# A change to a kernel

A Trainium2 kernel in raw Bass. Each change is traced through the code before it is run; then its result is given, and at the end why.

## The inputs

From the reference program:

~~~python
D_MODEL = 2048
BATCH = 1
SEQ = 256
DEPTH = 1
RET_HEADS = 8
RET_DK = 128
RET_DV = 256
RET_CHUNK = 128
POOL_WINDOWS = (2, 4, 8, 16)
POOL_GROUPS = len(POOL_WINDOWS)
POOL_DIM = 1024
POOL_GDIM = POOL_DIM // POOL_GROUPS
N_BRANCH = 2
PEER_HEADS = 8
PEER_NKEYS = 128
PEER_N_EXPERTS = PEER_NKEYS * PEER_NKEYS
PEER_DKEY = 256
PEER_DHALF = PEER_DKEY // 2
PEER_TOPK = 16
PEER_BLOCK = 128
ROPE_BASE = 10000.0
EPS = 1e-6
Q_DIM = RET_HEADS * RET_DK
V_DIM = RET_HEADS * RET_DV
SPLITS = (Q_DIM, Q_DIM, V_DIM, V_DIM, POOL_DIM, N_BRANCH * D_MODEL)
IN_COLS = sum(SPLITS)
kernel_name = "hybrid_retention_pool_peer_block"
_drawn_inputs = setup_inputs
def setup_inputs(seed: int = 0) -> dict:
    key = jax.random.key(seed)
    ks = jax.random.split(key, 16)
    f32 = jnp.float32
    nrm = lambda k, shape, scale: jax.random.normal(k, shape, f32) * scale
    return {
        "x": nrm(ks[0], (BATCH, SEQ, D_MODEL), 1.0),
        "norm1_w": 1.0 + nrm(ks[1], (DEPTH, D_MODEL), 0.02),
        "w_in": nrm(ks[2], (DEPTH, D_MODEL, IN_COLS), D_MODEL ** -0.5),
        "w_ret_o": nrm(ks[3], (DEPTH, V_DIM, D_MODEL), V_DIM ** -0.5),
        "w_pool_lin": nrm(ks[4], (DEPTH, POOL_GROUPS, POOL_GDIM, POOL_GDIM), POOL_GDIM ** -0.5),
        "pool_scale": 1.0 + nrm(ks[5], (DEPTH, POOL_DIM), 0.1),
        "w_pool_o": nrm(ks[6], (DEPTH, POOL_DIM, D_MODEL), POOL_DIM ** -0.5),
        "w_out": nrm(ks[7], (DEPTH, D_MODEL, D_MODEL), D_MODEL ** -0.5),
        "norm2_w": 1.0 + nrm(ks[8], (DEPTH, D_MODEL), 0.02),
        "peer_w_q": nrm(ks[9], (DEPTH, D_MODEL, PEER_HEADS * PEER_DKEY), D_MODEL ** -0.5),
        "peer_sub_keys": nrm(ks[10], (DEPTH, 2, PEER_NKEYS, PEER_DHALF), PEER_DHALF ** -0.5),
        "peer_u": nrm(ks[11], (DEPTH, PEER_N_EXPERTS, D_MODEL), D_MODEL ** -0.5),
        "peer_v": nrm(ks[12], (DEPTH, PEER_N_EXPERTS, D_MODEL), 0.5),
        "final_norm_w": 1.0 + nrm(ks[13], (D_MODEL,), 0.02),
    }
def setup_inputs(seed=0):
    import zlib
    import numpy as np
    out = dict(_drawn_inputs(seed))
    spreads = {}
    factors = {}
    for name, (base, spread) in spreads.items():
        noise = np.random.default_rng([zlib.crc32(name.encode()), seed]).standard_normal(out[name].shape)
        drawn = base * np.exp(spread * noise) if base else spread * noise
        out[name] = __import__('jax').numpy.asarray(drawn.astype(out[name].dtype))
    for name, factor in factors.items():
        out[name] = (out[name] * factor).astype(out[name].dtype)
    return out
~~~

## The kernel

This version passes the check below. Parts that the changes do not touch are left out, as marked.

~~~python
from contextlib import ExitStack
import numpy as np
import concourse.bass as bass
from concourse import mybir
F32 = mybir.dt.float32
F32R = mybir.dt.float32r
U32 = mybir.dt.uint32
ALU = mybir.AluOpType
ACT = mybir.ActivationFunctionType
AX_X = mybir.AxisListType.X
P = 128
D = 2048
SEQ = 256
NB = SEQ // P
KC = D // P
HEADS, DK, DV = 8, 128, 256
Q_DIM, V_DIM = HEADS * DK, HEADS * DV
POOL_WINDOWS = (2, 4, 8, 16)
POOL_GROUPS, POOL_DIM = len(POOL_WINDOWS), 1024
POOL_GDIM = POOL_DIM // POOL_GROUPS
POOL_KC = POOL_DIM // P
PEER_HEADS, NKEYS, TOPK = 8, 128, 16
# ... lines 23 to 25 left out
SLAB = 1024
HALF = 512
BANKS = NB * (SLAB // HALF)
# ... lines 29 to 32 left out
MIX_COLS = GATE0
MIX_SLABS = MIX_COLS // SLAB
GATE_SLABS = 2 * D // SLAB
D_SLABS = D // SLAB
# ... lines 37 to 40 left out
S_OUT = S_POOL + D_SLABS
S_Q = S_OUT + D_SLABS
S_END = S_Q + D_SLABS
def first_tile(slab):
    short = min(max(slab - S_POOL, 0), D_SLABS)
# ... lines 46 to 62 stand in the diff
    ang = np.arange(SEQ, dtype=np.float32)[:, None] * inv_freq[None, :]
    rope = np.stack([np.cos(ang), np.sin(ang)], 1).astype(np.float32)
    log_g = np.log(1.0 - 2.0 ** (-5.0 - np.arange(HEADS, dtype=np.float64)))
# ... lines 66 to 68 left out
    mask = decay.astype(np.float32)
    band = np.zeros((NB, P, POOL_GROUPS, SEQ), np.float32)
# ... lines 71 to 75 left out
    band = np.ascontiguousarray(band.transpose(1, 2, 0, 3))
    return {
        "rope": rope,
# ... lines 79 to 85 stand in the diff
        def sb(name, shape, dt=F32):
# ... lines 87 to 109 stand in the diff
        norm_b = sb("norm_b", [P, 2 * HEADS])
        norm_c = sb("norm_c", [P, 2 * HEADS])
        top_val = sb("top_val", [P, 2, TOPK])
        top_idx = sb("top_idx", [P, 2, TOPK], U32)
        best = sb("best", [P, TOPK])
        best_pos = sb("best_pos", [P, TOPK], U32)
# ... lines 116 to 150 stand in the diff
        x_landed = sem("x_landed")
        norm1_landed = sem("norm1_landed")
        const_landed = sem("const_landed")
        norm2_landed = sem("norm2_landed")
        final_landed = sem("final_landed")
        tile_landed = [sem(f"tile_landed{s}") for s in range(W_RING)]
        tile_hi = sem("tile_hi")
        tile_lo = sem("tile_lo")
        split_free = sem("split_free")
        bank_full = sem("bank_full")
        bank_free = sem("bank_free")
# ... lines 162 to 164 left out
        rows_ready = sem("rows_ready")
# ... lines 166 to 188 left out
        q_turned = sem("q_turned")
        q_hi = sem("q_hi")
        q_lo = sem("q_lo")
# ... lines 192 to 224 stand in the diff
            def __init__(self, eng, semaphore, base=0, apart=None):
                self.eng, self.sem, self.base, self.n, self.apart = eng, semaphore, base, 0, apart
            def __call__(self, ins):
                self.n += 1
                ins.then_inc(self.sem, 1)
                self.eng.wait_ge(self.sem, self.base + self.n)
                if self.apart is not None:
                    self.eng.sem_inc(self.apart, 1)
        block = ctx.enter_context(nc.Block())
        @block.sync
        def _(sp):
            sp.dma_start(x_sb[:, :, :], a["x"].rearrange("(t p) d -> p t d", p=P)).then_inc(x_landed, 16)
            sp.dma_start(norm1, a["norm1_w"].rearrange("(o d) -> o d", o=1).to_broadcast([P, D])).then_inc(norm1_landed, 16)
            def slab_tiles(w, col, t0, kc):
                for k in range(kc):
                    if not (isinstance(t0, int) and t0 + k < W_RING):
                        sp.wait_ge(tile_lo, t0 + (k + 1 - W_RING))
                    sp.dma_start(w_raw[:, k % W_RING, :], w[k * P:(k + 1) * P, bass.ds(col, SLAB)])\
                        .then_inc(tile_landed[k % W_RING], 16)
            sp.dma_start(ident[:, :], a["ident"]).then_inc(x_landed, 16)
            slab_tiles(a["w_in"], 0, 0, KC)
            for dst, src in const_loads:
                sp.dma_start(dst, src).then_inc(const_landed, 16)
# ... lines 248 to 251 left out
            sp.wait_ge(lin_full, POOL_GROUPS)
            sp.dma_start(norm2, a["norm2_w"].rearrange("(o d) -> o d", o=1).to_broadcast([P, D])).then_inc(norm2_landed, 16)
            with sp.Fori(0, D_SLABS) as j:
                slab_tiles(a["w_pool_o"], j * SLAB, first_tile(S_POOL) + j * POOL_KC, POOL_KC)
            with sp.Fori(0, D_SLABS) as j:
# ... lines 257 to 264 stand in the diff
            sp.wait_ge(stored, 16 * NB)
# ... lines 266 to 272 stand in the diff
                    pe.wait_ge(tile_lo, t0 + k + 1)
                    for t in range(NB):
                        for h in range(2):
                            b = 2 * t + h
                            if k == 0:
                                pe.wait_ge(bank_free, 4 * s + b + 1)
# ... lines 279 to 355 left out
            pe.wait_ge(lin_lo, POOL_GROUPS)
# ... lines 357 to 366 left out
            turn(3, h2, lambda f: [(rows_ready, 2 + (f // 2) % 2 + 1)])
            pe.wait_ge(turned_lo, 32)
            pe.wait_ge(keys_split, 1)
# ... lines 370 to 382 stand in the diff
                    for c in range(8):
                        o = misc[:, 2 * t + c // 4, (c % 4) * P:(c % 4 + 1) * P]
                        lh, ll = pact_hi[:, c, t * P:(t + 1) * P], pact_lo[:, c, t * P:(t + 1) * P]
                        rh, rl = keys_hi[:, c % 2, :], keys_lo[:, c % 2, :]
                        pe.matmul(o, lh, rh, start=True, stop=False)
# ... lines 388 to 419 stand in the diff
                    r = k % W_RING
                    act.wait_ge(split_free, t0 + k + 1)
                    act.wait_ge(tile_landed[r], landed(t0, k))
                    act.activation(w_hi[:, r, :], w_raw[:, r, :], ACT.Copy).then_inc(tile_hi, 1)
            def landed(t0, k):
                return t0 * (16 // W_RING) + 16 * (k // W_RING + 1)
            def turned_high(stage):
                for f in range(8):
# ... lines 428 to 431 left out
                    act.activation(act_hi[:, c:c + 4, t * P:(t + 1) * P],
                                   misc[:, f % 4, :].rearrange("p (c t) -> p c t", c=4), ACT.Copy).then_inc(turned_hi, 1)
            def squares(n0):
                for t in range(NB):
                    step(act.activation(junk, x_sb[:, t, :], ACT.Square, accum_out=norm_a[:, t:t + 1]))
                act.sem_inc(squares_done, 1)
                act.wait_ge(norm_step, n0)
                act.activation(norm_c[:, 0:NB], norm_b[:, 0:NB], ACT.Sqrt).then_inc(root_done, 1)
# ... lines 440 to 468 left out
            for f in range(POOL_GROUPS):
                act.wait_ge(lin_full, f + 1)
                for d in range(2):
                    m = act.activation(pact_hi[:, 2 * f + d, :], misc[:, f, d * SEQ:(d + 1) * SEQ], ACT.Copy,
                                       scale=pscale[:, 2 * f + d:2 * f + d + 1])
                m.then_inc(lin_hi, 1)
            for t in range(NB):
                act.activation(rows[:, t, G0:G0 + V_DIM], rows[:, t, G0:G0 + V_DIM], ACT.Silu).then_inc(silu_done, 1)
            act.wait_ge(norm_step, 2)
            act.activation(norm_c[:, :], norm_b[:, :], ACT.Sqrt).then_inc(root_done, 1)
            act.activation(keys_hi[:, :, :], keys_raw, ACT.Copy).then_inc(keys_hi_done, 1)
            for first, last in ((0, V0 // SLAB), (V0 // SLAB, GATE_SLABS)):
                if first:
                    act.wait_ge(ret_ready, NB)
                with act.Fori(first, last) as j:
                    tiles(j * KC + first_tile(S_GATE) + W_RING, KC)
                    for b in range(BANKS):
                        act.wait_ge(bank_full, 4 * j + (4 * S_GATE + b + 1))
                        act.activation(rows[:, b // 2, bass.ds(j * SLAB + (b % 2) * HALF, HALF)], bank[:, b, :],
                                       ACT.Sigmoid).then_inc(bank_free, 1)
# ... lines 489 to 496 left out
            act.wait_ge(bank_free, 4 * S_Q + BANKS)
            squares(3)
            turned_high(3)
# ... lines 500 to 506 stand in the diff
                    act.wait_ge(q_turned, 4 * j + f + 1)
                    act.activation(pact_hi[:, 4 * g:4 * g + 4, t * P:(t + 1) * P],
# ... lines 509 to 533 stand in the diff
                act.sem_inc(squares_done, 1)
            act.wait_ge(norm_step, 4)
# ... lines 536 to 542 stand in the diff
                    r = k % W_RING
                    dve.wait_ge(tile_hi, t0 + k + 1)
                    dve.tensor_tensor(w_lo[:, r, :], w_raw[:, r, :], w_hi[:, r, :].bitcast(F32), ALU.subtract)\
                        .then_inc(tile_lo, 1)
# ... lines 547 to 556 left out
            def inverse_root(n, width):
                dve.sem_inc(norm_step, 1)
# ... lines 559 to 593 left out
            dve.wait_ge(y_copied, HEADS)
# ... lines 595 to 603 left out
            for t in range(NB):
                for h in range(HEADS):
                    y = rows[:, t, V0 + h * DV:V0 + (h + 1) * DV]
# ... lines 607 to 613 stand in the diff
            with dve.Fori(0, GATE_SLABS) as j:
                tiles(j * KC + first_tile(S_GATE) + W_RING, KC)
            turned_low(1)
            with dve.Fori(0, D_SLABS) as j:
                tiles(j * KC + first_tile(S_RET) + W_RING, KC)
                for b in range(BANKS):
                    dve.wait_ge(bank_full, 4 * j + (4 * S_RET + b + 1))
                    g = rows[:, b // 2, bass.ds(j * SLAB + (b % 2) * HALF, HALF)]
                    dve.tensor_tensor(g, g, bank[:, b, :], ALU.mult).then_inc(bank_free, 1)
            with dve.Fori(0, D_SLABS) as j:
                tiles(j * POOL_KC + first_tile(S_POOL) + W_RING, POOL_KC)
                for b in range(BANKS):
                    dve.wait_ge(bank_full, 4 * j + (4 * S_POOL + b + 1))
                    g = rows[:, b // 2, bass.ds(j * SLAB + (D + (b % 2) * HALF), HALF)]
                    dve.tensor_tensor(g, g, bank[:, b, :], ALU.mult).then_inc(bank_free, 1)
            turned_low(2)
            with dve.Fori(0, D_SLABS) as j:
                tiles(j * KC + first_tile(S_OUT) + W_RING, KC)
                for b in range(BANKS):
                    dve.wait_ge(bank_full, 4 * j + (4 * S_OUT + b + 1))
                    g = x_sb[:, b // 2, bass.ds(j * SLAB + (b % 2) * HALF, HALF)]
                    dve.tensor_tensor(g, g, bank[:, b, :], ALU.add).then_inc(bank_free, 1)
# ... lines 636 to 638 left out
            for t in range(NB):
                dve.scalar_tensor_tensor(h2[:, t, :], x_sb[:, t, :], norm_a[:, t:t + 1], norm2, ALU.mult, ALU.mult)\
                    .then_inc(rows_ready, 1)
            turned_low(3)
            def q_low(j):
                for f in range(4):
                    t, g = f // 2, f % 2
                    dve.wait_ge(q_hi, 4 * j + f + 1)
                    dve.tensor_tensor(pact_lo[:, 4 * g:4 * g + 4, t * P:(t + 1) * P],
                                      misc[:, f, :].rearrange("p (c t) -> p c t", c=4),
# ... lines 649 to 655 stand in the diff
                st(m)
                for src, val, pos in pairs:
                    dve.max_index(pos[:, 0:8], val[:, 0:8], src)
# ... lines 659 to 661 left out
                for (src, val, pos), w in zip(pairs, work):
                    m = dve.max(val[:, 8:16], w)
                st(m)
# ... lines 665 to 672 stand in the diff
                           [tmp_a[:, p * NKEYS:(p + 1) * NKEYS] for p in range(2)])
                grid = [P, TOPK, TOPK]
                cand = tmp_b[:, 0:TOPK * TOPK]
                st(dve.tensor_tensor(cand.rearrange("p (a b) -> p a b", a=TOPK),
                                     top_val[:, 0, :].unsqueeze(2).to_broadcast(grid),
                                     top_val[:, 1, :].unsqueeze(1).to_broadcast(grid), ALU.add))
                two_rounds(st, [(cand, best[:, :], best_pos[:, :])], [tmp_a[:, 0:TOPK * TOPK]])
                st(dve.tensor_scalar(gate[:, bass.ds(u, 1), :].rearrange("p u k -> p (u k)"), best[:, :], best[:, 0:1], None,
# ... lines 681 to 745 stand in the diff
            step = Steps(pool, pool_step)
            ta = rope_tmp[:, 0:SLAB].rearrange("p (c f) -> p c f", f=DK // 2)
            tb = rope_tmp[:, SLAB:2 * SLAB].rearrange("p (h c f) -> p h c f", c=2, f=DK // 2)
            pool.wait_ge(const_landed, CONSTS)
            for n in range(2):
                pool.wait_ge(bank_free, 4 * (n + 1) + 4)
                for t in range(NB):
# ... lines 753 to 763 left out
                    pool.sem_inc(rope_done, 1)
            pool.wait_ge(silu_done, NB)
# ... lines 766 to 769 left out
            for f in range(8):
                j, t, h = f // 4, (f // 2) % 2, f % 2
                col = j * SLAB + h * HALF
# ... lines 773 to 808 stand in the diff
    from concourse.bass_utils import run_bass_kernel_spmd
    host = {
# ... lines 811 to 827 left out
~~~

## The check

Each version is built for the chip and then run in the instruction-level simulator with its race detector on. The run must end, and the outputs must be finite and agree with the reference within bounds. A version can fail by a data race, a semaphore race, a deadlock, NaN or inf, wrong values, a read of memory that it has not written, or a refusal by the build. The simulator fills memory that was never written with NaN and refuses most reads of bytes that still belong to an earlier tile.

## Change 1, to the kernel above

~~~diff
--- before.py
+++ after.py
@@ -46,17 +46,12 @@
     return slab * KC - short * (KC - POOL_KC)
 TILES = first_tile(S_END)
 W_RING = 4
-GATHER_RING = 4
+U_RING = 4
+V_RING = 4
+E_RING = 4
+PICK_RING = 4
 UNITS = NB * PEER_HEADS
 HEADS_PER_SLAB = SLAB // (2 * NKEYS)
-QUARTER = HEADS_PER_SLAB
-A_MASK = NB * MIX_COLS
-A_BAND = A_MASK + HEADS * SEQ
-A_WLIN = A_BAND + POOL_GROUPS * NB * SEQ
-ARENA = A_WLIN + POOL_GROUPS * 2 * POOL_GDIM
-A_URING = NB * D
-A_VRING = A_URING + GATHER_RING * D
-assert A_VRING + GATHER_RING * D <= ARENA
 def constants():
     half = DK // 2
     inv_freq = (ROPE_BASE ** (-np.arange(half, dtype=np.float32) / half)).astype(np.float32)
@@ -79,7 +74,7 @@
         "mask": mask.reshape(P, -1),
         "band": band.reshape(P, -1),
         "ident": np.eye(P, dtype=np.float32),
-        "iota": np.tile(np.arange(TOPK, dtype=np.float32), (P, 1)),
+        "iota": np.tile(np.arange(NKEYS, dtype=np.float32), (P, 1)),
     }
 def build(nc, a, out):
     with ExitStack() as ctx:
@@ -87,23 +82,17 @@
             return ctx.enter_context(nc.sbuf_tensor(name, shape, dt))
         def sem(name):
             return ctx.enter_context(nc.semaphore(name))
-        act_hi = sb("act_hi", [P, KC, SEQ], F32R)
-        act_lo = sb("act_lo", [P, KC, SEQ], F32R)
-        pact_hi = sb("pact_hi", [P, POOL_KC, SEQ], F32R)
-        pact_lo = sb("pact_lo", [P, POOL_KC, SEQ], F32R)
-        w_hi = sb("w_hi", [P, W_RING, SLAB], F32R)
-        w_lo = sb("w_lo", [P, W_RING, SLAB], F32R)
-        w_raw = sb("w_raw", [P, W_RING, SLAB])
         x_sb = sb("x_sb", [P, NB, D])
-        arena = sb("arena", [P, ARENA])
         rope_gate = sb("rope_gate", [P, 256])
         ident = sb("ident_sb", [P, P])
-        iota = sb("iota_sb", [P, TOPK])
+        iota = sb("iota_sb", [P, NKEYS])
+        zeros = sb("zeros", [P, P])
         pscale = sb("pscale_sb", [P, POOL_KC])
+        final_w = sb("final_w", [P, D])
         keys_hi = sb("keys_hi", [P, 2, NKEYS], F32R)
         keys_lo = sb("keys_lo", [P, 2, NKEYS], F32R)
         qk_tmp = sb("qk_tmp", [P, 1024])
-        probs_diag = sb("probs_diag", [P, 768])
+        probs_picks = sb("probs_picks", [P, 1024])
         stat = sb("stat", [P, 2 * HEADS, 6])
         mean_var = sb("mean_var", [P, 2 * HEADS, 2])
         norm_a = sb("norm_a", [P, 2 * HEADS])
@@ -116,35 +105,56 @@
         pos_ab = sb("pos_ab", [P, 2, TOPK], U32)
         expert_ab = sb("expert_ab", [P, 2, TOPK])
         expert = sb("expert", [P, UNITS, TOPK], U32)
-        idx = sb("idx", [P, 3, TOPK], U32)
+        weight = sb("weight", [P, UNITS, TOPK])
+        idx_u = sb("idx_u", [P, 2, TOPK], U32)
+        idx_v = sb("idx_v", [P, 2, TOPK], U32)
         dots = sb("dots", [P, TOPK])
         gelu = sb("gelu", [P, TOPK])
         gate_sum = sb("gate_sum", [P, 2])
-        weight = sb("weight", [P, TOPK])
+        expert_f = sb("expert_f", [P, P])
+        pick_int = sb("pick_int", [P, 3, P], U32)
+        pick = sb("pick", [P, 3, P])
+        pick_now = sb("pick_now", [P, 3, TOPK])
         rope = rope_gate[:, :].rearrange("p (t c f) -> p t c f", t=NB, c=2)
         gate = rope_gate[:, :].rearrange("p (u k) -> p u k", u=UNITS)
         keys_raw = expert[:, :, :].bitcast(F32).rearrange("p u k -> p (u k)").rearrange("p (h k) -> p h k", h=2)
         qk_t = qk_tmp[:, :].rearrange("p (r n t) -> p r n t", r=2, n=4)
         tmp_a, tmp_b = qk_tmp[:, 0:512], qk_tmp[:, 512:768]
         key_score = qk_tmp[:, 768:1024]
-        probs = probs_diag[:, :].rearrange("p (r t) -> p r t", r=2)
-        diag = probs_diag[:, 0:4 * P].rearrange("p (r t) -> p r t", r=4)
-        zeros = probs_diag[:, 4 * P:5 * P]
-        rows = arena[:, 0:NB * MIX_COLS].rearrange("p (t c) -> p t c", t=NB)
-        mask = arena[:, A_MASK:A_BAND].rearrange("p (h c) -> p h c", h=HEADS)
-        band = arena[:, A_BAND:A_WLIN].rearrange("p (g s t) -> p g s t", g=POOL_GROUPS, s=NB)
-        w_lin = arena[:, A_WLIN:ARENA].rearrange("p (g c d) -> p g c d", g=POOL_GROUPS, c=2)
+        staged = qk_tmp[:, :].rearrange("p (r b t) -> p r b t", r=4, b=NB)
+        probs = probs_picks[:, 0:768].rearrange("p (r t) -> p r t", r=2)
+        onehot = probs_picks[:, :].rearrange("p (r c k) -> p r c k", r=PICK_RING, c=2)
+        with ExitStack() as lay:
+            def first(name, shape, dt=F32):
+                return lay.enter_context(nc.sbuf_tensor(name, shape, dt))
+            act_hi = first("act_hi", [P, KC, SEQ], F32R)
+            act_lo = first("act_lo", [P, KC, SEQ], F32R)
+            pact_hi = first("pact_hi", [P, POOL_KC, SEQ], F32R)
+            pact_lo = first("pact_lo", [P, POOL_KC, SEQ], F32R)
+            w_hi = first("w_hi", [P, W_RING, SLAB], F32R)
+            w_lo = first("w_lo", [P, W_RING, SLAB], F32R)
+            w_raw = first("w_raw", [P, W_RING, SLAB])
+            rows = first("rows", [P, NB, MIX_COLS])
+            w_lin = first("w_lin", [P, POOL_GROUPS, 2, POOL_GDIM])
+        with ExitStack() as lay:
+            lay.enter_context(nc.sbuf_tensor("under_tables", [P, 2 * KC * SEQ], F32))
+            mask = lay.enter_context(nc.sbuf_tensor("mask_sb", [P, HEADS, SEQ], F32))
+            band = lay.enter_context(nc.sbuf_tensor("band_sb", [P, POOL_GROUPS, NB, SEQ], F32))
+        with ExitStack() as lay:
+            lay.enter_context(nc.sbuf_tensor("under_u_ring", [P, 6 * KC * SEQ], F32))
+            u_ring = lay.enter_context(nc.sbuf_tensor("u_ring", [P, U_RING, D], F32))
+        spread = [sb(f"spread{b}", [P, NKEYS, P]) for b in range(NB)]
+        h2 = sb("h2", [P, NB, D])
+        v_room = sb("v_room", [P, V_RING, D // 2])
+        e_ring = h2[:, :, :].rearrange("p b (r c) -> p (b r) c", r=2)
+        v_ring = v_room[:, :, :]
         h_rows = rows[:, :, 0:D]
         norm1 = rows[:, 0, D:2 * D]
-        norm2 = arena[:, A_WLIN:A_WLIN + D]
-        h2 = arena[:, 0:NB * D].rearrange("p (t c) -> p t c", t=NB)
-        u_ring = arena[:, A_URING:A_VRING].rearrange("p (r c) -> p r c", r=GATHER_RING)
-        v_ring = arena[:, A_VRING:A_VRING + GATHER_RING * D].rearrange("p (r c) -> p r c", r=GATHER_RING)
-        junk = arena[:, A_URING:A_URING + D]
-        q_rows = (junk.rearrange("p (t c) -> p t c", t=NB), w_raw[:, 0:2, :])
+        norm2 = v_room[:, 2:4, :].rearrange("p r c -> p (r c)")
+        junk = v_room[:, 0:2, :].rearrange("p r c -> p (r c)")
+        q_rows = v_room[:, 0:2, :]
         pooled = rows[:, 0, 0:2 * SLAB].rearrange("p (k t) -> p k t", k=POOL_KC)
         rope_tmp = rows[:, 0, G0:G0 + 2 * SLAB]
-        final_w = w_raw[:, 2:4, :].rearrange("p r c -> p (r c)")
         bank = ctx.enter_context(nc.psum_tensor("bank", [P, BANKS, HALF], F32))
         misc = ctx.enter_context(nc.psum_tensor("misc", [P, 4, HALF], F32))
         scores_all = misc[:, :, :].rearrange("p b c -> p (b c)")
@@ -192,33 +202,41 @@
         key_scores = sem("key_scores")
         topk_done = sem("topk_done")
         exp_done = sem("exp_done")
-        u_landed = [sem(f"u_landed{s}") for s in range(GATHER_RING)]
-        v_landed = [sem(f"v_landed{s}") for s in range(GATHER_RING)]
+        u_landed = [sem(f"u_landed{s}") for s in range(U_RING)]
+        v_landed = [sem(f"v_landed{s}") for s in range(V_RING)]
+        e_landed = [sem(f"e_landed{s}") for s in range(E_RING)]
         u_free = sem("u_free")
         v_free = sem("v_free")
-        idx_copied = sem("idx_copied")
-        dots_ready = sem("dots_ready")
+        e_free = sem("e_free")
         gelu_ready = sem("gelu_ready")
-        weight_ready = sem("weight_ready")
-        diag_ready = sem("diag_ready")
+        block_weighted = sem("block_weighted")
+        picks_turned = sem("picks_turned")
+        picks_ready = sem("picks_ready")
+        onehot_ready = sem("onehot_ready")
+        onehot_free = sem("onehot_free")
+        spread_copied = sem("spread_copied")
+        staged_ready = sem("staged_ready")
         y_peer_full = sem("y_peer_full")
         zeros_ready = sem("zeros_ready")
         dve_step = sem("dve_step")
         act_step = sem("act_step")
         pool_step = sem("pool_step")
         final_ready = sem("final_ready")
+        pick_copied = sem("pick_copied")
+        idx_doubled = sem("idx_doubled")
         dve_passed = sem("dve_passed")
         pool_passed = sem("pool_passed")
         stored = sem("stored")
-        V_AHEAD = 2 * TOPK
+        AHEAD = TOPK
         const_loads = [
             (keys_raw, a["peer_sub_keys"].rearrange("d (p k) -> d p k", p=2)),
             (rope, a["rope"].rearrange("(t p) c f -> p t c f", p=P)),
             (iota[:, :], a["iota"]),
+            (final_w[:, :], a["final_norm_w"].rearrange("(o d) -> o d", o=1).to_broadcast([P, D])),
             (pscale[:, :], a["pool_scale"]),
-            (arena[:, A_MASK:A_BAND], a["mask"]),
-            (arena[:, A_BAND:A_WLIN], a["band"]),
-            (w_lin, a["w_pool_lin"].rearrange("g (c p) d -> p g c d", p=P)),
+            (mask[:, :, :], a["mask"].rearrange("p (h t) -> p h t", h=HEADS)),
+            (band[:, :, :, :], a["band"].rearrange("p (g s t) -> p g s t", g=POOL_GROUPS, s=NB)),
+            (w_lin[:, :, :, :], a["w_pool_lin"].rearrange("g (c p) d -> p g c d", p=P)),
         ]
         CONSTS = 16 * len(const_loads)
         class Steps:
@@ -257,8 +275,13 @@
                 slab_tiles(a["w_out"], j * SLAB, first_tile(S_OUT) + j * KC, KC)
             with sp.Fori(0, D_SLABS) as j:
                 slab_tiles(a["peer_w_q"], j * SLAB, first_tile(S_Q) + j * KC, KC)
-            sp.wait_ge(tile_lo, TILES)
-            sp.dma_start(final_w, a["final_norm_w"].rearrange("(o d) -> o d", o=1).to_broadcast([P, D])).then_inc(final_landed, 16)
+            lower = a["peer_v"].rearrange("(i j) d -> j i d", j=NKEYS)
+            sp.wait_ge(u_free, AHEAD + U_RING + UNITS * TOPK)
+            with sp.Fori(0, NKEYS // E_RING) as i:
+                for r in range(E_RING):
+                    sp.wait_ge(e_free, i * E_RING + r + 1)
+                    sp.dma_start(e_ring[:, r, :], lower[bass.ds(i * E_RING + r, 1), :, 0:D // 2].rearrange("o i d -> i (o d)"))\
+                        .then_inc(e_landed[r], 16)
             for b in range(NB):
                 sp.wait_ge(final_ready, b + 1)
                 sp.dma_start(out[b * P:(b + 1) * P, :], h2[:, b, :]).then_inc(stored, 16)
@@ -266,7 +289,8 @@
         @block.tensor
         def _(pe):
             pe.sem_inc(split_free, W_RING)
-            pe.sem_inc(v_free, GATHER_RING + V_AHEAD)
+            pe.sem_inc(e_free, E_RING)
+            pe.sem_inc(onehot_free, PICK_RING)
             def slab(s, t0, kc, hi, lo):
                 for k in range(kc):
                     r = k % W_RING
@@ -370,13 +394,13 @@
             for j in range(D_SLABS):
                 slab(S_Q + j, first_tile(S_Q + j), KC, act_hi, act_lo)
                 if j:
-                    pe.wait_ge(topk_done, 2 * QUARTER * j)
+                    pe.wait_ge(topk_done, 2 * HEADS_PER_SLAB * j)
                 for f in range(4):
                     t, g = f // 2, f % 2
                     pe.wait_ge(bank_free, 4 * (S_Q + j) + BANKS + f + 1)
                     for c in range(4):
                         m = pe.transpose(misc[:, f, c * P:(c + 1) * P],
-                                         q_rows[j][:, t, (4 * g + c) * P:(4 * g + c + 1) * P], ident[:, :])
+                                         q_rows[:, t, (4 * g + c) * P:(4 * g + c + 1) * P], ident[:, :])
                     m.then_inc(q_turned, 1)
                 pe.wait_ge(q_lo, 4 * (j + 1))
                 for t in range(NB):
@@ -388,32 +412,41 @@
                         pe.matmul(o, lh, rl, start=False, stop=False)
                         m = pe.matmul(o, ll, rh, start=False, stop=True)
                     m.then_inc(key_scores, 1)
+            pe.wait_ge(topk_done, UNITS)
+            for b in range(NB):
+                pe.wait_ge(block_weighted, b + 1)
+                pe.transpose(bank[:, 0, 0:P], expert_f[:, :], ident[:, :])
+                pe.transpose(bank[:, 0, P:2 * P], weight[:, b * PEER_HEADS:(b + 1) * PEER_HEADS, :].rearrange("p u k -> p (u k)"),
+                             ident[:, :]).then_inc(picks_turned, 1)
+                with pe.Fori(b * PEER_HEADS, (b + 1) * PEER_HEADS) as i:
+                    for n in range(TOPK):
+                        pe.wait_ge(onehot_ready, i * TOPK + n + 1)
+                        if n % 4 == 0:
+                            pe.wait_ge(spread_copied, i * 4 + n // 4 + 1)
+                        m = pe.matmul(misc[:, n // 4, (n % 4) * P:(n % 4 + 1) * P], onehot[:, n % PICK_RING, 0, :],
+                                      onehot[:, n % PICK_RING, 1, :], start=True, stop=True)
+                        m.then_inc(onehot_free, 1)
             pe.wait_ge(zeros_ready, 1)
-            pe.wait_ge(bank_free, 4 * S_END + 4)
-            pe.wait_ge(topk_done, UNITS)
-            for acc in (bank, misc):
-                for n in range(4):
-                    pe.matmul(acc[:, n, :], zeros, x_sb[:, 0, n * HALF:(n + 1) * HALF], start=True, stop=False,
-                              skip_group_check=True)
-            for quarter in range(4):
-                acc = (bank, misc)[quarter % 2]
-                with pe.Fori(quarter * QUARTER, (quarter + 1) * QUARTER) as u:
-                    for k in range(TOPK):
-                        r = k % GATHER_RING
-                        pe.wait_ge(diag_ready, u * TOPK + k + 1)
-                        pe.wait_ge(v_landed[r], u * (16 * TOPK // GATHER_RING) + 16 * (k // GATHER_RING + 1))
-                        for n in range(4):
-                            m = pe.matmul(acc[:, n, :], diag[:, k % GATHER_RING, :], v_ring[:, r, n * HALF:(n + 1) * HALF],
+            pe.wait_ge(picks_ready, NB)
+            blank = zeros[:, :].unsqueeze(1).to_broadcast([P, HALF // P, P])
+            for n in range(BANKS):
+                pe.matmul(bank[:, n, :], zeros[:, :], blank, start=True, stop=False, skip_group_check=True)
+            with pe.Fori(0, NKEYS // E_RING) as i:
+                for r in range(E_RING):
+                    pe.wait_ge(staged_ready, i * E_RING + r + 1)
+                    pe.wait_ge(e_landed[r], i * 16 + 16)
+                    for b in range(NB):
+                        for h in range(2):
+                            m = pe.matmul(bank[:, 2 * b + h, :], staged[:, r, b, :], e_ring[:, r, h * HALF:(h + 1) * HALF],
                                           start=False, stop=False, skip_group_check=True)
-                        m.then_inc(v_free, 1)
-            for acc in (bank, misc):
-                for n in range(4):
-                    m = pe.matmul(acc[:, n, :], zeros, x_sb[:, 0, n * HALF:(n + 1) * HALF], start=False, stop=True,
-                                  skip_group_check=True)
+                    m.then_inc(e_free, 1)
+            for n in range(BANKS):
+                m = pe.matmul(bank[:, n, :], zeros[:, :], blank, start=False, stop=True, skip_group_check=True)
             m.then_inc(y_peer_full, 1)
         @block.scalar
         def _(act):
             act.sem_inc(bank_free, BANKS)
+            act.sem_inc(spread_copied, 4)
             step = Steps(act, act_step)
             def tiles(t0, n):
                 for k in range(n):
@@ -500,7 +533,7 @@
             def q_copy(j):
                 for b in range(BANKS):
                     act.wait_ge(bank_full, 4 * (S_Q + j) + b + 1)
-                    act.activation(q_rows[j][:, b // 2, (b % 2) * HALF:(b % 2 + 1) * HALF], bank[:, b, :], ACT.Copy)\
+                    act.activation(q_rows[:, b // 2, (b % 2) * HALF:(b % 2 + 1) * HALF], bank[:, b, :], ACT.Copy)\
                         .then_inc(bank_free, 1)
                 for f in range(4):
                     t, g = f // 2, f % 2
@@ -509,25 +542,49 @@
                                    misc[:, f, :].rearrange("p (c t) -> p c t", c=4), ACT.Copy).then_inc(q_hi, 1)
             def numerators(u0, n):
                 act.activation(gate[:, bass.ds(u0, n), :], gate[:, bass.ds(u0, n), :], ACT.Exp).then_inc(exp_done, n)
+            def gelu_unit(u):
+                act.wait_ge(u_free, u * TOPK + (AHEAD + U_RING + TOPK))
+                act.activation(gelu[:, :], dots[:, :], ACT.Gelu).then_inc(gelu_ready, 1)
+            def spread_out(b, i, n):
+                act.wait_ge(onehot_free, i * TOPK + (4 * n + 4 + PICK_RING))
+                t0 = i * TOPK + (4 * n - b * P)
+                act.activation(spread[b][:, :, bass.ds(t0, 4)], misc[:, n, :].rearrange("p (t k) -> p k t", t=4), ACT.Copy)\
+                    .then_inc(spread_copied, 1)
             tiles(first_tile(S_Q) + W_RING, KC)
             q_copy(0)
-            with act.Fori(0, 3) as i:
-                act.wait_ge(topk_done, 2 * i + 2)
-                numerators(2 * i, 2)
-                tiles(i * W_RING + (first_tile(S_Q + 1) + W_RING), W_RING)
+            act.wait_ge(topk_done, 4)
+            numerators(0, 4)
+            tiles(first_tile(S_Q + 1) + W_RING, W_RING)
+            gelu_unit(0)
             act.wait_ge(topk_done, 8)
-            numerators(6, 2)
+            numerators(PEER_HEADS, 4)
+            tiles(first_tile(S_Q + 1) + 2 * W_RING, 2 * W_RING)
+            gelu_unit(1)
             q_copy(1)
+            gelu_unit(2)
+            act.wait_ge(topk_done, 12)
+            numerators(4, 4)
+            for u in range(3, 6):
+                gelu_unit(u)
             act.wait_ge(topk_done, UNITS)
-            numerators(8, 8)
-            with act.Fori(0, UNITS) as u:
-                act.wait_ge(dots_ready, u + 1)
-                act.activation(gelu[:, :], dots[:, :], ACT.Gelu).then_inc(gelu_ready, 1)
-                act.wait_ge(weight_ready, u + 1)
-                for k in range(TOPK):
-                    act.wait_ge(v_free, u * TOPK + (V_AHEAD + k + 1))
-                    act.activation(diag[:, k % GATHER_RING, :], ident[:, :], ACT.Copy, scale=weight[:, k:k + 1])\
-                        .then_inc(diag_ready, 1)
+            numerators(PEER_HEADS + 4, 4)
+            for u in range(6, 8):
+                gelu_unit(u)
+            with act.Fori(PEER_HEADS, UNITS) as u:
+                for n in range(4):
+                    spread_out(0, u - PEER_HEADS, n)
+                gelu_unit(u)
+            with act.Fori(PEER_HEADS, UNITS) as i:
+                for n in range(4):
+                    spread_out(1, i, n)
+            act.wait_ge(topk_done, UNITS)
+            with act.Fori(0, NKEYS // E_RING) as i:
+                for r in range(E_RING):
+                    act.wait_ge(e_free, i * E_RING + r + 1)
+                    for b in range(NB):
+                        m = act.activation(staged[:, r, b, :], spread[b][:, bass.ds(i * E_RING + r, 1), :]
+                                           .rearrange("p o t -> p (o t)"), ACT.Copy)
+                    m.then_inc(staged_ready, 1)
             for b in range(NB):
                 act.wait_ge(resid_ready, b + 1)
                 step(act.activation(junk, x_sb[:, b, :], ACT.Square, accum_out=norm_a[:, b:b + 1]))
@@ -536,7 +593,8 @@
             act.activation(norm_c[:, 0:NB], norm_b[:, 0:NB], ACT.Sqrt).then_inc(root_done, 1)
         @block.vector
         def _(dve):
-            dve.sem_inc(u_free, GATHER_RING)
+            dve.sem_inc(u_free, AHEAD + U_RING)
+            dve.sem_inc(v_free, AHEAD + V_RING)
             step = Steps(dve, dve_step)
             def tiles(t0, n):
                 for k in range(n):
@@ -607,7 +665,7 @@
                     n = t * HEADS + h
                     m = dve.tensor_scalar(y, y, mean_var[:, n, 0:1], norm_a[:, n:n + 1], ALU.subtract, ALU.mult)
                 m.then_inc(y_normed, 1)
-            dve.memset(zeros, 0.0).then_inc(zeros_ready, 1)
+            dve.memset(zeros[:, :], 0.0).then_inc(zeros_ready, 1)
             dve.wait_ge(keys_hi_done, 1)
             dve.tensor_tensor(keys_lo[:, :, :], keys_raw, keys_hi[:, :, :].bitcast(F32), ALU.subtract)\
                 .then_inc(keys_split, 1)
@@ -649,7 +707,6 @@
                                       pact_hi[:, 4 * g:4 * g + 4, t * P:(t + 1) * P].bitcast(F32), ALU.subtract)\
                         .then_inc(q_lo, 1)
             TOPK_STEPS = 16
-            topk_base = step.n
             def two_rounds(st, pairs, work):
                 for src, val, pos in pairs:
                     m = dve.max(val[:, 0:8], src)
@@ -665,8 +722,8 @@
                 for (src, val, pos), w in zip(pairs, work):
                     m = dve.max_index(pos[:, 8:16], val[:, 8:16], w)
                 st(m)
-            def top_experts(slab_no, n, u):
-                st = Steps(dve, dve_step, u * TOPK_STEPS + topk_base, dve_passed)
+            def top_experts(n, u, base):
+                st = Steps(dve, dve_step, base, dve_passed)
                 s = key_score[:, :]
                 st(dve.tensor_copy(s, scores_all[:, bass.ds(n * 2 * NKEYS, 2 * NKEYS)]))
                 two_rounds(st, [(s[:, p * NKEYS:(p + 1) * NKEYS], top_val[:, p, :], top_idx[:, p, :]) for p in range(2)],
@@ -681,65 +738,107 @@
                                      ALU.subtract))
                 dve.tensor_single_scalar(pos_ab[:, 0, :], best_pos[:, :], 4, ALU.logical_shift_right)
                 st(dve.tensor_single_scalar(pos_ab[:, 1, :], best_pos[:, :], TOPK - 1, ALU.bitwise_and))
-                pick = tmp_a[:, :].rearrange("p (h k j) -> p h k j", h=2, k=TOPK)
+                hits = tmp_a[:, :].rearrange("p (h k j) -> p h k j", h=2, k=TOPK)
                 for p in range(2):
-                    m = dve.tensor_tensor(pick[:, p, :, :], pos_ab[:, p, :].unsqueeze(2).to_broadcast(grid),
-                                          iota[:, :].unsqueeze(1).to_broadcast(grid), ALU.is_equal)
+                    m = dve.tensor_tensor(hits[:, p, :, :], pos_ab[:, p, :].unsqueeze(2).to_broadcast(grid),
+                                          iota[:, 0:TOPK].unsqueeze(1).to_broadcast(grid), ALU.is_equal)
                 st(m)
                 for p in range(2):
-                    m = dve.tensor_tensor(pick[:, p, :, :], pick[:, p, :, :],
+                    m = dve.tensor_tensor(hits[:, p, :, :], hits[:, p, :, :],
                                           top_idx[:, p, :].unsqueeze(1).to_broadcast(grid), ALU.mult)
                 st(m)
-                st(dve.tensor_reduce(expert_ab[:, :, :], pick, AX_X, ALU.add))
+                st(dve.tensor_reduce(expert_ab[:, :, :], hits, AX_X, ALU.add))
                 st(dve.scalar_tensor_tensor(expert[:, bass.ds(u, 1), :].rearrange("p u k -> p (u k)"), expert_ab[:, 0, :],
                                             float(NKEYS), expert_ab[:, 1, :], ALU.mult, ALU.add))
                 assert st.n <= TOPK_STEPS
                 if st.n < TOPK_STEPS:
                     dve.sem_inc(dve_step, TOPK_STEPS - st.n)
                 dve.sem_inc(topk_done, 1)
+            def top_heads(j, b, h, n=2):
+                before = step.n
+                with dve.Fori(0, n) as i:
+                    top_experts(i + (b * HEADS_PER_SLAB + h), i + (b * PEER_HEADS + j * HEADS_PER_SLAB + h),
+                                i * TOPK_STEPS + before)
+                step.n += n * TOPK_STEPS
+            UNIT_STEPS = 3
+            def dot_products(u0, n):
+                before = step.n
+                b = u0 // PEER_HEADS
+                with dve.Fori(u0, u0 + n) as u:
+                    st = Steps(dve, dve_step, (u - u0) * UNIT_STEPS + before)
+                    for k in range(TOPK):
+                        r = k % U_RING
+                        dve.wait_ge(u_landed[r], u * (16 * TOPK // U_RING) + 16 * (k // U_RING + 1))
+                        dve.tensor_tensor_reduce(out=u_ring[:, r, :], in0=u_ring[:, r, :], in1=h2[:, b, :], scale=1.0,
+                                                 scalar=0.0, op0=ALU.mult, op1=ALU.add, accum_out=dots[:, k:k + 1])\
+                            .then_inc(u_free, 1)
+                    g = gate[:, bass.ds(u, 1), :].rearrange("p u k -> p (u k)")
+                    dve.wait_ge(exp_done, 4 if u0 < 4 else 12 if u0 < 8 else 16)
+                    st(dve.tensor_reduce(gate_sum[:, 0:1], g, AX_X, ALU.add))
+                    st(dve.reciprocal(gate_sum[:, 1:2], gate_sum[:, 0:1]))
+                    dve.wait_ge(gelu_ready, u + 1)
+                    st(dve.scalar_tensor_tensor(weight[:, bass.ds(u, 1), :].rearrange("p u k -> p (u k)"), gelu[:, :],
+                                                gate_sum[:, 1:2], g, ALU.mult, ALU.mult))
+                step.n += n * UNIT_STEPS
+            def turn_picks(b):
+                step(dve.tensor_copy(expert_f[:, :], expert[:, b * PEER_HEADS:(b + 1) * PEER_HEADS, :].rearrange("p u k -> p (u k)")))
+                dve.sem_inc(block_weighted, 1)
+                dve.wait_ge(picks_turned, b + 1)
+                if b:
+                    dve.wait_ge(onehot_ready, P)
+                dve.tensor_copy(pick[:, 2, :], bank[:, 0, P:2 * P])
+                step(dve.tensor_copy(pick_int[:, 0, :], bank[:, 0, 0:P]))
+                dve.tensor_single_scalar(pick_int[:, 1, :], pick_int[:, 0, :], 7, ALU.logical_shift_right)
+                step(dve.tensor_single_scalar(pick_int[:, 2, :], pick_int[:, 0, :], NKEYS - 1, ALU.bitwise_and))
+                step(dve.tensor_copy(pick[:, 0:2, :], pick_int[:, 1:3, :]))
+                dve.sem_inc(picks_ready, 1)
             tiles(first_tile(S_Q) + W_RING, KC)
             q_low(0)
             dve.wait_ge(key_scores, 2)
-            with dve.Fori(0, 3) as i:
-                for e in range(2):
-                    top_experts(0, 2 * i + e, 2 * i + e)
-                tiles(i * W_RING + (first_tile(S_Q + 1) + W_RING), W_RING)
-            for n in (6, 7):
-                top_experts(0, n, n)
+            top_heads(0, 0, 0, 4)
+            tiles(first_tile(S_Q + 1) + W_RING, W_RING)
+            dot_products(0, 1)
+            top_heads(0, 1, 0, 4)
+            tiles(first_tile(S_Q + 1) + 2 * W_RING, 2 * W_RING)
+            dot_products(1, 1)
             q_low(1)
             dve.wait_ge(key_scores, 4)
-            with dve.Fori(0, 8) as n:
-                top_experts(1, n, n + 8)
-            base = topk_base + UNITS * TOPK_STEPS
-            UNIT_STEPS = TOPK + 2
-            for quarter in range(4):
-                b = quarter % 2
-                with dve.Fori(quarter * QUARTER, (quarter + 1) * QUARTER) as u:
-                    st = Steps(dve, dve_step, u * UNIT_STEPS + base)
+            dot_products(2, 1)
+            top_heads(1, 0, 0, 4)
+            dot_products(3, 1)
+            top_heads(1, 1, 0)
+            dot_products(4, 1)
+            top_heads(1, 1, 2)
+            dot_products(5, 3)
+            turn_picks(0)
+            dot_products(PEER_HEADS, PEER_HEADS)
+            turn_picks(1)
+            with dve.Fori(0, PEER_HEADS) as i:
+                for n in range(TOPK):
+                    dve.wait_ge(onehot_free, i * TOPK + (P + n + 1))
+                    key = [pick[:, c, bass.ds(i * TOPK + n, 1)] for c in range(3)]
+                    dve.tensor_scalar(onehot[:, n % PICK_RING, 0, :], iota[:, :], key[0], None, ALU.is_equal)
+                    dve.tensor_scalar(onehot[:, n % PICK_RING, 1, :], iota[:, :], key[1], key[2], ALU.is_equal, ALU.mult)\
+                        .then_inc(onehot_ready, 1)
+            for b in range(NB):
+                before = step.n
+                with dve.Fori(b * PEER_HEADS, (b + 1) * PEER_HEADS) as u:
+                    acc = x_sb[:, b, D // 2:D]
                     for k in range(TOPK):
-                        r = k % GATHER_RING
-                        dve.wait_ge(u_landed[r], u * (16 * TOPK // GATHER_RING) + 16 * (k // GATHER_RING + 1))
-                        st(dve.tensor_tensor_reduce(out=u_ring[:, r, :], in0=u_ring[:, r, :], in1=h2[:, b, :], scale=1.0,
-                                                    scalar=0.0, op0=ALU.mult, op1=ALU.add, accum_out=dots[:, k:k + 1]))
-                        dve.sem_inc(u_free, 1)
-                    dve.sem_inc(dots_ready, 1)
-                    g = gate[:, bass.ds(u, 1), :].rearrange("p u k -> p (u k)")
-                    dve.wait_ge(exp_done, u + 1)
-                    st(dve.tensor_reduce(gate_sum[:, 0:1], g, AX_X, ALU.add))
-                    st(dve.reciprocal(gate_sum[:, 1:2], gate_sum[:, 0:1]))
-                    dve.wait_ge(gelu_ready, u + 1)
-                    dve.wait_ge(diag_ready, u * TOPK)
-                    dve.scalar_tensor_tensor(weight[:, :], gelu[:, :], gate_sum[:, 1:2], g, ALU.mult, ALU.mult)\
-                        .then_inc(weight_ready, 1)
-            step.base, step.n = base + UNITS * UNIT_STEPS, 0
+                        r = k % V_RING
+                        dve.wait_ge(v_landed[r], u * (16 * TOPK // V_RING) + 16 * (k // V_RING + 1))
+                        dve.wait_ge(v_free, u * TOPK + (AHEAD + V_RING + k))
+                        dve.scalar_tensor_tensor(acc, v_ring[:, r, :], weight[:, bass.ds(u, 1), k:k + 1].rearrange("p u k -> p (u k)"),
+                                                 acc, ALU.mult, ALU.add).then_inc(v_free, 1)
             dve.wait_ge(y_peer_full, 1)
-            for b, acc in enumerate((bank, misc)):
-                step(dve.tensor_tensor(x_sb[:, b, :], x_sb[:, b, :], acc[:, :, :].rearrange("p b c -> p (b c)"), ALU.add))
+            dve.wait_ge(v_free, AHEAD + V_RING + UNITS * TOPK)
+            for b in range(NB):
+                step(dve.tensor_tensor(x_sb[:, b, 0:D // 2], x_sb[:, b, 0:D // 2],
+                                       bank[:, 2 * b:2 * b + 2, :].rearrange("p b c -> p (b c)"), ALU.add))
                 dve.sem_inc(resid_ready, 1)
             norm_factor(4, 4)
-            dve.wait_ge(final_landed, 16)
             for b in range(NB):
-                dve.scalar_tensor_tensor(h2[:, b, :], x_sb[:, b, :], norm_a[:, b:b + 1], final_w, ALU.mult, ALU.mult)\
+                dve.scalar_tensor_tensor(h2[:, b, :], x_sb[:, b, :], norm_a[:, b:b + 1], final_w[:, :], ALU.mult, ALU.mult)\
                     .then_inc(final_ready, 1)
         @block.gpsimd
         def _(pool):
@@ -773,36 +872,63 @@
                 pool.wait_ge(bank_free, 4 * (S_POOL + 1) + f + 1)
                 pool.tensor_tensor(rows[:, t, col:col + HALF], rows[:, t, col:col + HALF], rows[:, t, D + col:D + col + HALF],
                                    ALU.add).then_inc(mixed_ready, 1)
-            def take_idx(u, slot, n):
-                pool.wait_ge(topk_done, u + 1)
-                pool.wait_ge(v_free, u * TOPK + GATHER_RING)
-                pool.tensor_copy(idx[:, slot, :], expert[:, bass.ds(u, 1), :].rearrange("p u k -> p (u k)"))\
-                    .then_inc(idx_copied, 1)
-                pool.wait_ge(idx_copied, u + 1)
-            def gather(table, ring, landed, slot, k):
+            def take_idx(u, idx, slot, free, ring):
+                pool.wait_ge(free, u * TOPK + ring)
+                step_at(u, pool.tensor_copy(idx[:, slot, :], expert[:, bass.ds(u, 1), :].rearrange("p u k -> p (u k)")))
+            def gather(table, ring, landed, free, idx, u, slot, k):
+                r = k % ring.shape[1]
+                pool.wait_ge(free, u * TOPK + (AHEAD + k + 1))
+                pool.sem_inc(pool_passed, 1)
                 pool.indirect_dma_start(
-                    out=ring[:, k % GATHER_RING, :], out_offset=None, in_=table,
+                    out=ring[:, r, :], out_offset=None, in_=table,
                     in_offset=bass.IndirectOffsetOnAxis(ap=idx[:, slot, k:k + 1], axis=0),
-                ).then_inc(landed[k % GATHER_RING], 16)
-            def gather_u(u, slot, k):
-                pool.wait_ge(u_free, u * TOPK + k + 1)
+                ).then_inc(landed[r], 16)
+            base = [step.n]
+            def step_at(u, ins):
+                ins.then_inc(pool_step, 1)
+                pool.wait_ge(pool_step, u + (base[0] + 1))
                 pool.sem_inc(pool_passed, 1)
-                gather(a["peer_u"], u_ring, u_landed, slot, k)
-            def gather_v(u, slot, k):
-                pool.wait_ge(v_free, u * TOPK + (V_AHEAD + k + 1))
+            def gathers_u(u, slot, first_block_tokens):
+                take_idx(u, idx_u, slot, u_free, U_RING)
+                for k in range(TOPK):
+                    gather(a["peer_u"], u_ring, u_landed, u_free, idx_u, u, slot, k)
+                    if first_block_tokens is not None and k >= U_RING and k % 3 == 1:
+                        i, n0 = first_block_tokens, (k - U_RING) // 3 * 4
+                        if n0 == 0:
+                            pool.wait_ge(picks_ready, 1)
+                            step2(i, pool.tensor_copy(pick_now[:, :, :], pick[:, :, bass.ds(i * TOPK, TOPK)]))
+                        for n in range(n0, n0 + 4):
+                            pool.wait_ge(onehot_free, i * TOPK + n + 1)
+                            pool.sem_inc(pool_passed, 1)
+                            pool.tensor_scalar(onehot[:, n % PICK_RING, 0, :], iota[:, :], pick_now[:, 0, n:n + 1], None,
+                                               ALU.is_equal)
+                            pool.tensor_scalar(onehot[:, n % PICK_RING, 1, :], iota[:, :], pick_now[:, 1, n:n + 1],
+                                               pick_now[:, 2, n:n + 1], ALU.is_equal, ALU.mult).then_inc(onehot_ready, 1)
+            def step2(i, ins):
+                ins.then_inc(pick_copied, 1)
+                pool.wait_ge(pick_copied, i + 1)
                 pool.sem_inc(pool_passed, 1)
-                gather(a["peer_v"], v_ring, v_landed, slot, k)
-            take_idx(0, 0, 0)
-            for k in range(TOPK):
-                gather_u(0, 0, k)
-            with pool.Fori(0, (UNITS - 1) // 3) as i:
-                for m in range(3):
-                    take_idx(3 * i + m + 1, (m + 1) % 3, 0)
+            def units_u(u0, n, found, tokens=False):
+                pool.wait_ge(topk_done, found)
+                with pool.Fori(u0 // 2, (u0 + n) // 2) as i:
+                    for m in range(2):
+                        gathers_u(2 * i + m, m, 2 * i + (m - PEER_HEADS) if tokens else None)
+            found_after = lambda j, b, h: j * 2 * HEADS_PER_SLAB + b * HEADS_PER_SLAB + h
+            units_u(0, 2, found_after(0, 0, 2))
+            units_u(2, 2, found_after(0, 0, 4))
+            units_u(4, 4, found_after(1, 0, 4))
+            units_u(8, 8, found_after(1, 1, 4), True)
+            base[0] += UNITS
+            upper = a["peer_v"].rearrange("e (s c) -> (e s) c", s=2)
+            pool.wait_ge(rows_ready, 2 * NB)
+            with pool.Fori(0, UNITS // 2) as i:
+                for m in range(2):
+                    u = 2 * i + m
+                    take_idx(u, idx_v, m, v_free, V_RING)
+                    pool.tensor_scalar(idx_v[:, m, :], idx_v[:, m, :], 2.0, 1.0, ALU.mult, ALU.add).then_inc(idx_doubled, 1)
+                    pool.wait_ge(idx_doubled, u + 1)
                     for k in range(TOPK):
-                        gather_u(3 * i + m + 1, (m + 1) % 3, k)
-                        gather_v(3 * i + m, m, k)
-            for k in range(TOPK):
-                gather_v(UNITS - 1, (UNITS - 1) % 3, k)
+                        gather(upper, v_ring, v_landed, v_free, idx_v, u, m, k)
 def kernel(x, norm1_w, w_in, w_ret_o, w_pool_lin, pool_scale, w_pool_o, w_out, norm2_w, peer_w_q,
            peer_sub_keys, peer_u, peer_v, final_norm_w):
     import concourse.bacc as bacc
~~~

### Trace

1. Hunks in order.
 - Constants: `U_RING`, `V_RING`, `E_RING`, `PICK_RING` = 4; arena offsets removed; iota widened to 128.
 - Buffers: arena replaced by `first(...)` tensors, overlaid `mask`/`band` and `u_ring`, `spread[0..1]`, own `h2`, `v_room`, resident `final_w` and `zeros`.
 - Semaphores: `e_landed`, `e_free`, `onehot_*`, `spread_copied`, `staged_ready`, `picks_*`, `block_weighted`, `pick_copied`, `idx_doubled`.
 - SP: streams the lower half of `peer_v` into `e_ring` (over `h2`).
 - PE: turns picks, one-hot matmuls into `misc`, dense matmuls into `bank`.
 - ACT: gelu units, `spread_out`, `staged`.
 - DVE: interleaved top-k and dot products, `turn_picks`, one-hots, upper-half accumulation.
 - Pool: u gathers, block 0 one-hots, v gathers with doubled indices.

2. Space by overlay, in fp32 words per partition. `first`: act_hi and act_lo 4096 each, pact_hi and pact_lo 2048 each, w_hi, w_lo, w_raw 4096 each, making 24576. `rows` is 2·MIX_COLS. With V, gates, pool and Q/K, MIX_COLS = 1024+1024+2048+2048+1024 = 7168, so `rows` is 14336; `w_lin` is 2048. The first layout ends at 40960. After each `lay` closes, the next allocation starts at its base. Mask/band: under 8192, mask 2048, band 2048, ending at 12288. u_ring: under 24576, then 8192, ending at 32768. Spread: 2·16384 = 32768, then h2 4096, v_room 4096, ending at 40960, exactly the first layout's end.

3. What each overlay covers, relative to the base: act_hi 0–4096, act_lo 4096–8192, pact_hi 8192–10240, pact_lo 10240–12288, w_hi 12288–16384, w_lo 16384–20480, w_raw 20480–24576, rows 24576–38912, w_lin 38912–40960. Mask lies on pact_hi, band on pact_lo. u_ring 24576–32768 lies on the first rows block (24576–31744) and 1024 words of the second. spread0 is 0–16384 (act, pact, w_hi), spread1 16384–32768 (w_lo, w_raw, u_ring). h2 is 32768–36864, in the rows of block 1. v_room is 36864–40960: its first 2048 words are rows[1] columns 5120–7168, its last 2048 exactly w_lin, where the old `norm2` stood.

4. Fixed space: x_sb 4096, rope_gate 256, ident 128, iota 128, zeros 128, pscale 8, final_w 2048, keys 512, qk_tmp 1024, probs_picks 1024, stat 96, mean_var 32, norm 48. Then top 64, best 32, pos 64, expert 256, weight 256, idx 64, dots/gelu 32, gate_sum 2, expert_f 128, pick_int 384, pick 384, pick_now 48. That is about 11242 words. With 40960 it is 52202 words = 208808 bytes. The limit is about 208 KiB, about 212,800 bytes. The left-out small names and 32-byte padding are far less than the roughly 4,000 bytes left. Space closes.

5. Mask over pact_hi: is mask dead before pact_hi is written? The first pact_hi write printed is ACT `lin_hi`, after `lin_full`, which follows pooling. Band is read by the pooling matmuls that feed `lin_full`. But `pact_lo` is written by DVE, and `pooled` feeds a left-out stage. If that stage used pact_hi before retention ended, mask would be hit. The lines are left out, while `pooled` in rows[0] and `lin_full` precede the first printed pact use. Retention scores precede `ret_ready`. ACT's lin_hi block stands before Silu and the gates, while `y_copied` on DVE is waited for before the statistics. Mask is read in retention on DVE; the order of ACT's lin_hi against it is in left-out lines 440 to 468 and 559 to 593. PE order helps: `pe.wait_ge(lin_lo, POOL_GROUPS)` follows the retention part, and lin_full follows it only if PE runs pooling after retention. This cannot be settled from the printed lines.

6. Does h2 (32768–36864) meet live rows? It is rows[1] columns 1024–5120. h2 is written after S_OUT. The mixed rows in columns 0–2048 are transposed for stage 2 (turned into act_hi), and S_OUT consumes act_hi, so rows are dead. `norm2` lands after `lin_full = 4` over w_lin, whose last read is the lin matmuls. `junk`, v_room[0:2], is rows[1] columns 5120–7168. Squares(3) writes it after `bank_free, 4*S_Q+BANKS`. Earlier squares at norm 1 write junk before rows are filled; `norm1` is rows[0] columns 2048–4096 and not under it. h_rows in rows[1] is columns 0–2048 only. Closed.

7. q_rows is now one buffer, v_room[0:2]. q_copy(1) overwrites q_rows after `bank_full 4*(S_Q+1)+b+1`. q_rows of slab 0 is read by PE transposes before slab(S_Q+1) in PE order, and the ACT q_hi step waited `q_turned`. Closed. The last q_rows read against v gathers: v gathers begin after all u gathers, whose `topk_done` wait of 14 implies key_scores 4. Closed. `norm2` is read by DVE; `rows_ready >= 4` guards it.

8. w_raw under spread1: spread1 is written by ACT in the second Fori, after `gelu_unit` 15. spread1 also covers u_ring; gelu_unit(15) waits `u_free >= 15·16+24 = 264 = AHEAD+U_RING+256`, so every u row has been consumed. spread0 over act_hi: first copy at u=8, after top-k 16, which implies q scores done. act_hi (S_Q) and pact are last read by PE before key_scores 4. Closed.

9. u_ring over rows: the first gather waits `topk_done >= 2`, well after rows died. `take_idx` waits `u_free >= 16u+4`. At u=0 the preload is 20. Slot reuse: unit u writes slot u%2, last used by u−2, whose gathers must have read their indices. A wait of 16u+4 means 16u−16 rows consumed beyond 20, i.e. units up to u−2 complete. Gather k waits 16u+16+k+1; minus 20 gives 16u+k−3 consumed, the ring distance of 4. Closed.

10. `found_after(0,0,2)`=2, (0,0,4)=4; (1,0,4) = 8+4 = 12; (1,1,4)=16. DVE order: units 0–3 of block 0, slab 0 (4 done), then 8–11 (8 done), then 4–7 (12), then 12–15 (16). Units 2,3 need 4; 4–7 need 12; 8–15 need 16. DVE dot_products(4) stands after top_heads(1,1,0), past 12. dot_products(5,3) is past 16. Closed.

11. ACT against DVE deadlock. ACT: topk 4, numerators(0,4), tiles of W_RING, gelu 0. DVE: tiles, dots 0 with `exp_done 4`. ACT waits topk 8, numerators(8,4) gives exp 8, tiles of 8. The argument `2 * W_RING` plus 8 tiles: first_tile+W_RING..+8, then +8..+16, hence 4+8 = 12 of 16 tiles. What of the offset W_RING? `tiles(first_tile(S_Q)+W_RING, KC)` starts 4 tiles past the slab's first tile. Its `tile_hi` count is t0+k+1 with the base; the S_Q call covers up to first_tile(S_Q+1)+4, so 12 remain. Closed. gelu 1, q_copy(1), gelu 2. DVE dots(1), then q_low(1) precedes dots 2: dots 1 needs gelu 1, which ACT gives before q_copy. gelu 2 follows q_copy(1), as DVE has it. ACT then waits topk 12, reached after dots 2. Unit 3 needs gelu 3, whose `exp_done 4` is met. Units 4–7 wait exp 12, given at topk 12. Units 8 and up wait 16. Closed.

12. dots reuse: gelu u reads dots at `u_free` 16u+36; DVE's next unit writes dots after its wait `gelu_ready u+1`. The accumulator `dots` is signalled by `u_free`. Closed. `gate` reads: exp for units 8–11 is done at exp 8. Closed.

13. PE: `m.then_inc(onehot_free,1)`; a one-hot for index m waits onehot_free ≥ m+1 with preload 4, so matmul m−4 is done. misc bank n: PE waits `spread_copied >= 4i + n/4 + 1` with preload 4, so the copy of the same bank from i−1 is finished. ACT waits onehot_free 16i+4n+8: matmul 16i+4n+3 complete. PE then writes other banks. First write to misc follows `topk_done 16`, after the DVE copy of scores. Closed. Each start=True matmul only clears its bank's bits; no accumulation is open there.

14. `bank[:,0]` transposes: `expert_f` and `weight` for block b, [128,128] each, after `block_weighted`. DVE reads after `picks_turned`. For b=1 PE writes bank 0 again after block 0's Fori, which needs picks. Can block 1's `turn_picks` overwrite `pick` while Pool reads? Pool copies `pick_now` and its last one-hot raises `onehot_ready` to 128, which DVE awaits. `expert_f` for block 1 is written after block 0's turn. Closed.

15. Pool tokens: k ≥ 4 and k%3==1 gives k = 4, 7, 10, 13, with n0 = 0, 4, 8, 12. i runs 0–7. Pool waits `picks_ready 1` inside unit 8's gathers at k=4; DVE reaches turn_picks(0) after unit 7. PE needs `onehot_ready` progress and spread_copied; ACT's spread_out precedes gelu_unit(u), needing all 16 one-hots of the unit. These sit at k=13, and gathers 14 and 15 wait only DVE. Gather k=4 needs unit 8 row 0 consumed; DVE proceeds. Unit 9 gather k waits on unit 8's rows. DVE finishes dots 8 and waits gelu 8; ACT waits spread copies, needing Pool tokens after gathers k≤13 of unit 8, whose rows DVE has consumed. No cycle. `pick_now` rewrites in the same engine: the wait of `step_at` in the next unit's `take_idx` stands between the previous Pool reads and the rewrite. Closed.

16. The two Pool tensor_scalars share one increment. The Trainium skill says each core starts N+1 after its share of N, and completion of the second needs all eight cores. The first is thus finished on every core. DVE's pair is also in order by strict FIFO, the pipeline draining before the next starts.

17. probs_picks one-hots are fp32 over old probs, long dead. Is `zeros` written? The memset is printed. Zero matmul with `blank` [P,4,P] is 512 columns. bank 0's open group starts after `picks_ready 2`, after DVE read it.

18. E stream: SP waits `u_free 276`? AHEAD+U_RING+UNITS·TOPK = 16+4+256 = 276. Step 8's figure was wrong: 15·16+36 = 276 as well, so its conclusion stands. h2's last read is unit 15's dots, closed. lower[j] has rows i·128+j, columns 0–1023; partition i matches onehot's row axis (key0 = id>>7), and spread[b][i, j, t] holds the weight. staged[:, r, b, :] is [i,t]. Correct orientation. Staged covers qk_tmp; tmp use ended with topk 16. Staged slot reuse waits e_free. e_landed wait 16i+16 is right, and SP does not issue into r before e_free.

19. Spread copy: misc (t k) → k t, out [P,128,4]; t0 for block 1 = i·16+4n−128. Good. At block 1 DVE one-hots wait `onehot_free i·16+P+n+1`: 128+m+1. Good. DVE key reads `pick[:, c, ds]`.

20. V: upper row 2e+1, half 1024. idx doubling of U32 up to 32767 is exact in fp32. take_idx(v_free) preload 20, same proof. `base[0] += UNITS` matches 16 steps. DVE acc waits v_free u·16+20+k, which serialises each add. Gather waits `v_free` but v_landed per slot. v_room[0:2] was also junk and v_room[2:4] norm2, both dead. ACT junk after `resid_ready` follows v_free complete. Final h2 write follows y_peer_full. `weight` for DVE was written long before.

21. Weighing. Steps 7 to 20 close every count. The riskiest new access is spread1 over u_ring, closed by the `u_free` wait of `gelu_unit(15)`. What remains is mask/band under pact (step 5), resting on left-out lines, and spread as a multi-name overlay. The printed lines show no fault, so the forecast is a pass.

Verdict before the run: it passes the check (chance of passing: 71 in 100).

### Result

The version failed with a data race.

~~~text
RaceCondition: Single-core race (core 0)
READ(spread1) without proper synchronization with prior op WRITE(spread1) which is Activation instruction #499, but this READ is only synchronized with Activation instructions through #498.
Prior Instruction I-4314 : ACT Activation out=[dt.float32@spread1_set:R[Activation_tmp_4312][[16384, 128], [128, 128], [1, 4]]] in=[dt.float32@misc_set:[[2048, 128], [1, 128], [128, 4]], 0, 1, 0] func=ActivationFunctionType.Copy  update:S[spread_copied]++1
Current Instruction I-4367 : ACT Activation out=[dt.float32@qk_tmp_set+128:[[1024, 128], [1, 128]]] in=[dt.float32@spread1_set:R[Activation_tmp_4365][[16384, 128], [1, 128]], 0, 1, 0] func=ActivationFunctionType.Copy  update:S[staged_ready]++1
~~~

## Trying a fix

The message has ACT's copy I-4367 into `staged` reading `spread1`, which ACT's own I-4314 wrote. I-4314 raises `spread_copied` and is Activation instruction #499; the reader is ordered only behind #498. The change ends block 1 with `spread_out(1, i, n)` and then starts the `staged` Fori. Between them stand `topk_done` and `e_free` waits, which top-k and the PE preload can already satisfy. The final copy's `onehot_free` wait precedes that copy and cannot show its completion. Program order on one engine does not make this read safe. A repair needs completion of every spread copy: preload 4 plus 16 units times 4 copies gives 68. One wait on `spread_copied` before the Fori covers both `spread` tensors. Other printed same-engine chains carry such waits, for example `v_free` between additions into `acc`.

~~~diff
--- before.py
+++ after.py
@@ -579,4 +579,5 @@
                     spread_out(1, i, n)
             act.wait_ge(topk_done, UNITS)
+            act.wait_ge(spread_copied, 4 + UNITS * 4)
             with act.Fori(0, NKEYS // E_RING) as i:
                 for r in range(E_RING):
~~~

The count 68 is reached only when the last copy of block 1 completes, so every `staged` read follows every `spread` write. No deadlock is added: that copy needs `onehot_free` 260, which is preload 4 plus all 256 matmuls, and neither count needs `staged`. No space is used. The remaining risk is a hidden fault in the later dense matmuls, the upper-half additions or the final norm, whose printed counts close. Chance of passing: 82 in 100.

The patched version passed the check.

The run confirms that the wait for 68 removes the race and hides no second fault that this check finds; the patched version was not run on a chip. The patch cures the fault and keeps the whole change. Its wait also stands before the first `spread[0]` copy, so that copy can no longer overlap the last `spread[1]` writes. Placing it before the first `b = 1` read would keep that overlap, but no run tested this.

## Why change 1 failed

The message shows this: ACT's read of what it wrote needs a wait or an explicit drain that covers the write. Before the change ACT wrote `diag` for PE, which waited for `diag_ready`. The Trainium skill's VectorE page says AWS's compiler treats a same-engine read-after-write as needing a semaphore. For the chip it is unclear: a `spread[0]` copy stands in between, and the measured stale reads concern other pairs.

The trace in hindsight. No step asked what orders ACT's read of `spread[b]` behind ACT's own writes. Step 18 checked the orientation of `staged`, slot reuse through `e_free` and the load of `e_ring`, but did not look for a wait between `spread_out` and `act.activation(staged[:, r, b, :], spread[b]...`. Step 21 called `spread1` the riskiest access, yet looked only at its overlay with `u_ring`.

The printed code shows the gap: in the failing version `spread_copied` is awaited only by PE, up to 64, while its final value is 68. Through PE's waits ACT therefore learns of 60 copies out of 64.

Step 16 also argued for DVE's two `tensor_scalar` writes from "the pipeline draining before the next starts"; the Trainium skill's VectorE page warns that this DRAIN is not a data-visibility fence. The passing run found no race on that pair, so only the reason given is weak. Step 8's equation of 264 with `AHEAD+U_RING+256` was false, and step 18 corrected it to 276. Step 7 gave the last u gathers a `topk_done` wait of 14; `found_after(1, 1, 4)` is 16, as step 10 has it, and step 7's conclusion stands. Step 21's claim that steps 7 to 20 close every count was false, because none of them compared the final `spread_copied` with a wait before the reads.

To carry over. When an engine fills a buffer in a loop and later reads it itself, work out the value that the completion semaphore has, preload included, once the last write that the read touches is complete. Unless another ordering covers that write, the engine must await at least this value, directly or through another engine, before the read. A wait left between them may be on an unrelated semaphore that is already met.
